# A change to a kernel

A Trainium2 kernel in raw Bass. Each change is traced through the code before it is run; then its result is given, and at the end why.

## The inputs

From the reference program:

~~~python
D_MODEL = 1024
BATCH = 1
SEQ = 512
DEPTH = 1
DEC_BATCH = 8
DEC_SEQ = 1
PAST_LEN = 1024
PAGE_SIZE = 128
HEAD_DIM = 64
POOL_WINDOWS = (2, 4, 8, 16)
POOL_WIDTH = D_MODEL // 4
POOL_GROUP = POOL_WIDTH // len(POOL_WINDOWS)
POOL_STATE = max(POOL_WINDOWS) - 1
NSA_WIDTH = D_MODEL // 2
NSA_HEADS = NSA_WIDTH // HEAD_DIM
NSA_KV_HEADS = 2
NSA_REP = NSA_HEADS // NSA_KV_HEADS
N_BRANCH = 3
CMP_BLOCK = 32
CMP_STRIDE = 16
CMP_HIDDEN = 2 * HEAD_DIM
SEL_BLOCK = 64
SEL_TOPK = 16
CMP_PER_SEL = SEL_BLOCK // CMP_STRIDE
WINDOW = 512
FORCE_BONUS = 1000.0
MEM_LEN = 256
MEM_WIDTH = D_MODEL - POOL_WIDTH - NSA_WIDTH
MEM_HEADS = 4
MEM_HEAD_DIM = MEM_WIDTH // MEM_HEADS
ROPE_DIM = HEAD_DIM // 4
ROPE_THETA = 500000.0
N_EXPERT_GROUPS = 4
EXPERTS_PER_GROUP = 8
TOP_K_INNER = 2
EXPERT_FF = 512
Q_BLOCK = 128
N_KV_SLOTS = 4
NSA_KV_WIDTH = N_BRANCH * 2 * NSA_KV_HEADS * HEAD_DIM
GATE_WIDTH = NSA_HEADS * N_BRANCH
EPS = 1e-6
~~~

The reference program's inputs, by name, type and shape:

~~~text
x_prompt: float32 [1, 512, 1024]
x_sample: float32 [8, 1, 1024]
cache_kv: float32 [1, 80, 128, 4, 2, 64]
cache_win: float32 [1, 8, 512, 2, 2, 64]
state_pool: float32 [1, 8, 15, 256]
cache_mem_kv: float32 [1, 8, 256, 2, 4, 64]
page_table: int32 [8, 8]
mem_prompt: float32 [1, 256, 1024]
g_attn: float32 [1, 1024]
w_in: float32 [1, 1024, 1816]
g_q: float32 [1, 64]
g_k: float32 [1, 3, 64]
pe_cmp: float32 [1, 2, 32, 64]
w_cmp1: float32 [1, 2, 2048, 128]
w_cmp2: float32 [1, 2, 128, 64]
w_pool: float32 [1, 4, 64, 64]
s_pool: float32 [1, 256]
g_mem: float32 [1, 1024]
w_mem_kv: float32 [1, 1024, 512]
g_mq: float32 [1, 64]
g_mk: float32 [1, 64]
g_mix: float32 [1, 1024]
w_out: float32 [1, 1024, 1024]
g_ffn: float32 [1, 1024]
w_router1: float32 [1, 1024, 4]
b_router1: float32 [1, 4]
w_router2: float32 [1, 1024, 4, 8]
b_router2: float32 [1, 4, 8]
w_gate: float32 [1, 4, 8, 1024, 512]
w_up: float32 [1, 4, 8, 1024, 512]
w_down: float32 [1, 4, 8, 512, 1024]
~~~

## The kernel

This version passes the check below. Parts that the changes do not touch are left out, as marked.

~~~python
from contextlib import ExitStack
import concourse.bass as bass
from concourse import mybir
F32 = mybir.dt.float32
BF16 = mybir.dt.bfloat16
I32 = mybir.dt.int32
U32 = mybir.dt.uint32
ALU = mybir.AluOpType
ACT = mybir.ActivationFunctionType
AX = mybir.AxisListType
P = 128
D = 1024
KD = D // P
T = 512
NB = 8
PAST = 1024
PAGE = 128
HD = 64
R, G = 4, 2
# ... lines 20 to 27 left out
TILES = T // P
ROWS = [P] * TILES + [NB]
NC_P = T // 16 - 1
NC_S = PAST // 16 - 1
NSEQ = NB + 1
N_ITEMS = 2 + TILES + 1
ORDER = [0, 1, NB] + list(range(2, NB))
HALVES = [(s, hf) for s in ORDER for hf in range(2 if s < NB else 1)]
KP = ORDER.index(NB)
U0, Q0, K0, M0, V0, G0 = 0, 256, 768, 1152, 1408, 1792
ZW = 1816
ZC = ZW // 4
NG = (V0 - Q0) // HD
# ... lines 41 to 43 left out
KF = FF // P
CAP = 64
NTOK = T + NB
NOVER = (2 * NTOK) // (CAP + 1)
NTILE = NEXP + NOVER
QMAX = (NTOK - 1) // CAP
UNIT = KD * FF
HALF = UNIT // 2
RING = 11
PARTS = 4 * KD * CAP + 2 * FF + D
# ... lines 54 to 66 left out
C_EI = C_E8 + 8
C_TOK = C_EI + 64
C_CAP = C_TOK + TILES + 1
C_SEL = C_CAP + QMAX
C_HALF = C_SEL + 16 * NB
C_LAST = C_HALF + 1
C_SLOT = C_LAST + 1
CW = C_SLOT + CAP
# ... lines 75 to 77 left out
ROUTE = [(TILES + 1) * n for n in (36, 72, NEXP, 2 * NEXP, 2 * NEXP, 2 * NEXP, 2 * CAP)]
# ... lines 79 to 83 left out
def constants():
# ... lines 85 to 100 left out
    for w, win in enumerate(WINDOWS):
# ... lines 102 to 104 left out
        before = ((tout + P - tin < win) & (tout + P - tin > 0)) / np.float32(win)
        first = ((tin <= tout) & (tout - tin < win)) / np.minimum(tout + 1, win).astype(np.float32) - eye
        for j, m in enumerate((own, before, first)):
# ... lines 108 to 123 left out
    c[:, C_CAP:C_CAP + QMAX] = CAP * np.arange(1, QMAX + 1)
    c[:, C_TOK:C_TOK + 5] = i[:, None] + P * np.arange(5)[None, :]
    c[:, C_HALF] = i >= CAP
    rank = np.arange(CAP)
    turn, at = rank // 16, rank % 16
    c[:, C_SLOT + 32 * (turn // 2) + turn % 2 + 2 * np.where(turn % 2 == 0, at, 15 - at)] = rank
    c[:, C_LAST] = np.where(i % CAP == 0, NTOK - 1, FAR)
# ... lines 131 to 135 left out
class Chain:
    def __init__(self, eng, sem):
        self.eng, self.sem, self.n = eng, sem, 0
    def then(self, ins):
        self.n += 1
        ins.then_inc(self.sem, 1)
        self.eng.wait_ge(self.sem, self.n)
class Kernel:
    def __init__(self, nc, ins, outs):
        self.nc, self.ins, self.outs = nc, ins, outs
        self.stack = ExitStack()
        self.n_sems, self.stage_sems = 0, []
    def sb(self, name, shape, dt=F32, stack=None):
        return (stack or self.stack).enter_context(self.nc.sbuf_tensor(name, shape, dt))
    def sem(self, name, stack):
        self.n_sems += 1
        s = self.nc.alloc_semaphore(f"{name}_{self.n_sems}")
        if stack is not self.stack:
            self.stage_sems.append(s)
        return s
# ... lines 156 to 161 left out
    def c(self, at, n, rows=P):
        return self.consts[0:rows, at:at + n]
    def front_parts(self, sizes):
        parts, at = [], 0
        for n in sizes:
            parts.append(self.front[:, at:at + n])
            at += n
        return parts
    def project(self):
        nc, I, O = self.nc, self.ins, self.outs
        st = ExitStack()
        first, sample = 2, 3
# ... lines 174 to 186 left out
        w_mem = self.raw[:, 2:4, :, :, :].rearrange("p s a b c -> p (s a b) c")
        xin2 = self.xg
        xin = [xin2[:, 0, :], xin2[:, 1, :], self.w_b[:, 6 * ZW:6 * ZW + D], self.raw[:, 0, 1, :, :].rearrange("p b c -> p (b c)"),
               xbuf[:, 0:D], xbuf[:, D:2 * D], xbuf[:, 2 * D:3 * D]]
        at = 6 * ZW + D + n_items * NG + 2 * KD
        xTs = self.w_b[:, at:at + KD * NB].rearrange("p (k n) -> p k n", k=KD)
        gstat = self.w_b[:, 6 * ZW + D:6 * ZW + D + n_items * NG].rearrange("p (t n) -> p t n", n=NG)
        g_cols = self.w_b[:, 6 * ZW + D + n_items * NG:6 * ZW + D + n_items * NG + 2 * KD].rearrange("p (j k) -> p j k", j=2)
        S = lambda n: self.sem(n, st)
        ident_in, consts_in, gains_in, head_in = S("ident_in"), S("consts_in"), S("gains_in"), S("head_in")
        win_in, wmem_in = [S(f"win_in{j}") for j in range(4)], [S(f"wmem_in{j}") for j in range(2)]
        x_in = [S(f"x_in{j}") for j in range(len(xin))]
        dve_step = S("dve_step")
        rstd_ready, row_scaled, xT_in_psum, xT_ready, z_in_psum, z_ready = (S(n) for n in (
            "rstd_ready", "row_scaled", "xT_in_psum", "xT_ready", "z_in_psum", "z_ready"))
        ms_ready, rms_ready, sq_ready, gms_ready, grms_ready, z_done, stored = (S(n) for n in (
# ... lines 203 to 205 left out
        self.kv_stored = S("kv_stored")
        self.norm_done, self.turned_x, self.z_made, self.z_kept, self.heads_done, self.stored = ms_ready, xT_in_psum, z_in_psum, z_ready, z_done, stored
        memz = self.raw[:, 0, 0, :, :]
        xs = [I["mem"][j * P:(j + 1) * P, :] for j in range(2)] + [I["x"][t * P:t * P + ROWS[t], :] for t in tile_of[first:]]
        def zt(t):
            return memz[:, t, :] if t < first else z[:, tile_of[t], :]
        def turned_rows(t):
            return xTs if t == sample else xT[:, slot[t], :, :]
        def groups(t):
            return (0, MH) if t < first else (Q0, NG)
        chunks = [1, 1] + [4] * (TILES + 1)
        self.z_chunks = sum(chunks)
        self.heads_all = N_ITEMS + 1
        done = lambda t: sum(chunks[:t])
        def in_psum(t, a):
            if t < first:
                return pz[:, t, :]
            return self.ps[32 * a:32 * a + NB, 6 + a // 2, 0:ZC] if t == sample else pz[:, a, 0:ZC]
        def sync(sp):
# ... lines 225 to 227 left out
            sp.dma_start(self.consts[:, C_ID:C_ID + P], I["consts"][:, C_ID:C_ID + P]).then_inc(ident_in, 16)
            for j in range(2):
                sp.dma_start(w_mem[:, 4 * j:4 * j + 4, :], I["w_mem"].rearrange("(p k) n -> p k n", k=KD)[:, 4 * j:4 * j + 4, :]).then_inc(wmem_in[j], 16)
                load_x(j + 1)
            for j in range(4):
                sp.dma_start(early[:, 2 * j:2 * j + 2, :] if j < 3 else late[:, :, :], I["w_in"].rearrange("(p k) n -> p k n", k=KD)[:, 2 * j:2 * j + 2, :]).then_inc(win_in[j], 16)
                if j == 0:
                    sp.dma_start(g_head[:, :], I["g_head"].partition_broadcast(P)).then_inc(head_in, 16)
# ... lines 236 to 238 left out
            sp.dma_start(self.consts[:, C_CAUS:CW], I["consts"][:, C_CAUS:CW]).then_inc(consts_in, 16)
            load_x(5)
            load_x(6)
            for j in range(2):
                sp.wait_ge(z_done, j + 1)
                sp.dma_start(O["mem_p"][j * P:(j + 1) * P, :], memz[:, j, :]).then_inc(stored, 16)
# ... lines 245 to 250 stand in the diff
                self.load_half(sp, i)
            sp.dma_start(self.w1[:, :, :, :], I["w_cmp1"].rearrange("q (l p) n -> p q l n", p=P)).then_inc(self.w1_in, 16)
            sp.dma_start(self.pe_pos[:, :, :], I["pe"]).then_inc(self.w1_in, 16)
            for i in range(2, 4):
                self.load_half(sp, i)
            k3 = lambda t, r: z[0:r, t, K0:K0 + 384].rearrange("p (b c) -> p b c", b=3)
            v3 = lambda t, r: z[0:r, t, V0:V0 + 384].rearrange("p (b c) -> p b c", b=3)
            for n in range(first, n_items):
# ... lines 259 to 261 left out
                if t < TILES:
                    kv, win, at, kv_stored = O["kv_p"], O["win_p"], t * P, self.kv_stored
                else:
                    kv, win, at, kv_stored = O["kv_s"], None, 0, stored
                dst = kv[at:at + r, :].rearrange("p (b s c) -> p b s c", b=2, s=2)
                sp.dma_start(dst[:, :, 0, :], k3(t, r)[:, 0:2, :]).then_inc(kv_stored, 16)
                sp.wait_ge(z_ready, done(n + 1))
                sp.dma_start(dst[:, :, 1, :], v3(t, r)[:, 0:2, :]).then_inc(kv_stored, 16)
                if t < TILES:
                    sp.dma_start(win[at:at + r, 0:128], k3(t, r)[:, 2, :]).then_inc(stored, 16)
                    sp.dma_start(win[at:at + r, 128:256], v3(t, r)[:, 2, :]).then_inc(stored, 16)
# ... lines 273 to 279 left out
        def gpsimd(pool):
            pool.wait_ge(win_in[3], 16)
            src = I["cache_win"].rearrange("(b n) c -> b (n c)", b=NB)
            dst = O["win_s"].rearrange("(b n) c -> b (n c)", b=NB)
            w = (T - 1) * 256
            pool.dma_start(dst[:, 0:w].rearrange("b (a n) -> b a n", a=7), src[:, 256:256 + w].rearrange("b (a n) -> b a n", a=7)).then_inc(self.moved, 16)
            src = I["state_pool"].rearrange("(b n) c -> b (n c)", b=NB)
            dst = O["pool_s"].rearrange("(b n) c -> b (n c)", b=NB)
            pool.dma_start(dst[:, 0:(STATE - 1) * 256], src[:, 256:STATE * 256]).then_inc(self.moved, 16)
        def vector(dve):
# ... lines 290 to 298 left out
            def take_x(t):
# ... lines 300 to 305 left out
                nc.vector.tensor_tensor(turned_rows(t)[:, :, 0:r], pt[:, :, 0:r], g_cols[:, 1 if t < first else 0, :].unsqueeze(2).broadcast_to([P, KD, r]),
                                        ALU.mult).then_inc(xT_ready, 1)
            def heads(t, lo, hi, part):
                r, n = rows[t], hi - lo
                at, w = groups(t)[0] + lo * HD, n * HD
                buf = zt(t)[0:r, at:at + w]
# ... lines 312 to 321 left out
                last = nc.vector.tensor_tensor(buf, buf, g_head[0:r, V0 - Q0:V0 - Q0 + w] if t < first else g_head[0:r, lo * HD:hi * HD], ALU.mult)
                if t < first or lo > 0:
# ... lines 324 to 330 left out
                if t == first:
# ... lines 332 to 336 left out
                nc.vector.tensor_tensor(x1, rot[:, 0, :, :], rot[:, 1, :, :], ALU.subtract)
# ... lines 338 to 350 left out
        def scalar(act):
            act.dma_start(g_cols[:, :, :], I["g_rows"].rearrange("j (p k) -> p j k", k=KD)).then_inc(gains_in, 16)
# ... lines 353 to 355 left out
            def keep(t, a):
                act.wait_ge(z_in_psum, done(t) + a + 1)
                dst = memz[:, t, :] if t < first else zt(t)[0:rows[t], a * ZC:(a + 1) * ZC]
# ... lines 359 to 362 left out
            def squares(t, lo, hi, part):
                r, at = rows[t], groups(t)[0]
                if t >= 2 and lo == 0:
                    act.wait_ge(z_done, t - 1)
                nc.scalar.activation(junk[0:r, t % 2, lo * HD:hi * HD], zt(t)[0:r, at + lo * HD:at + hi * HD], ACT.Square).then_inc(sq_ready, 1)
# ... lines 368 to 400 left out
        def tensor(pe):
# ... lines 402 to 412 left out
            def bank_free(t, a):
                if t == first and a < 2:
                    pe.wait_ge(z_ready, a + 1)
                if t > sample:
                    pe.wait_ge(z_ready, done(first if t == sample + 1 else t - 1) + a + 1)
            def product(t, a, k):
                r = rows[t]
                rhs = w_in[k][:, a * ZC:(a + 1) * ZC] if t >= first else w_mem[:, k, :]
# ... lines 421 to 425 left out
            for t in range(n_items):
                if first < t < n_items - 1:
                    turn(t + 1)
                pe.wait_ge(xT_ready, t + 1)
                if t < first:
# ... lines 431 to 436 left out
                elif t == first or t == sample:
                    for a in range(4):
                        bank_free(t, a)
                    for k in range(KD):
                        if t == first and k % 2 == 0:
# ... lines 442 to 444 left out
                        if t == first and k == 5:
                            turn(t + 1)
                else:
                    for a in range(chunks[t]):
                        bank_free(t, a)
                        for k in range(KD):
                            product(t, a, k)
        st.close()
# ... lines 453 to 458 stand in the diff
                sp.dma_start(dst[:, c, :, 0:256], self.outs["kv_p"][256 * c:256 * c + 256, 0:256].rearrange("(p t) c -> p t c", t=2)).then_inc(self.kv_in[i % 4], 16)
            return
        src = self.ins["cache_kv"].rearrange("(g p t) c -> g p (t c)", p=64, t=2)
        for pg in range(4):
            at = sp.value_load(self.pages[0:1, bass.ds(s * NB + 4 * hf + pg, 1)], min_val=0, max_val=src.shape[0] - 1)
# ... lines 464 to 476 stand in the diff
        S = lambda n: self.sem(n, st)
        raw, w1 = self.raw, self.w1
        kvc = self.xg.rearrange("p u (c a t d) -> p u c a t d", c=2, a=4, t=2)
        NG3 = 3 * G * NC_S
        xk, KsT, KwT, KmT, gxk, _, xv, gxv, _, Q, Qm, w2, w2pad, imp, scb, sst, kTn, gat, g64, hbias, zb, _, winK, memK = self.front_parts(
            (3072, 1024, 512, 512, NG3, 182, 3072, NG3, 290, NB * 72, 2 * NB * 36, 128, 256, 96, 64, 16, 16, 24, 3, 2, 256, 35, 1024, 1024))
        XT = [a.rearrange("p (s g r m) -> p s g r m", s=3, g=G, r=8) for a in (xk, xv)]
# ... lines 484 to 496 left out
        wk_in, mk_in = self.wk_in, self.mk_in = tuple([S(f"{n}_in{j}") for j in range(2)] for n in ("wk", "mk"))
        v_in, w_in_, zeroed, steps_d, vs_ready, xt_cleared, pe_ready = (S(n) for n in (
            "v_in", "cmp_w_in", "zeroed", "stream_dve", "vs_ready", "xt_cleared", "pe_ready"))
        small_in_psum, q_ready, turned, out_a, out_d, sorted_ = (S(n) for n in (
            "small_in_psum", "q_ready", "turned", "out_a", "out_d", "sorted"))
        hid_in_psum, hx_ready, he_ready, gel_ready, kc_in_psum, vc_in_psum, kc_ready, vc_ready = (S(n) for n in (
            "hid_in_psum", "hx_ready", "he_ready", "gel_ready", "kc_in_psum", "vc_in_psum", "kc_ready", "vc_ready"))
        gate_out, gate_in, gclamp, gexp, gsig = (S(n) for n in ("gate_out", "gate_in", "gclamp", "gexp", "gsig"))
# ... lines 505 to 511 stand in the diff
        smp = TILES
        units = {s: 8 if s < NB else 2 for s in ORDER}
        first = {s: sum(units[r] for r in ORDER[:j]) for j, s in enumerate(ORDER)}
        NUNIT = sum(units.values())
        half_of = {h: i for i, h in enumerate(HALVES)}
        slot_of = {s: j % 3 for j, s in enumerate(ORDER)}
# ... lines 518 to 521 left out
        def after_half(i):
            s, hf = HALVES[i]
            return first[s] + (2 if s == NB else 5 + hf)
        def half_free(eng, i):
            eng.wait_ge(sorted_, i + 1)
            eng.wait_ge(vs_ready, sum(s < NB for s, _ in HALVES[:i + 1]))
            eng.wait_ge(turned, after_half(i))
        late = self.w_a[:, 2048:6144]
        Vm = [self.w_a[:, at:at + 2048].rearrange("p (b j d) -> p b j d", b=4, j=2) for at in (6144, 0)]
# ... lines 531 to 541 left out
        def vector(dve):
            ch = Chain(dve, steps_d)
            def out(s):
                for u in range(1, units[s], 2):
                    dve.wait_ge(turned, first[s] + u + 1)
                    src = ps[:, bank_of[first[s] + u], :]
                    if u < 4:
                        dst = XT[u % 2][:, slot_of[s], :, :, 32 * (u // 2):32 * (u // 2) + 32]
                        src = src.rearrange("p (g m r) -> p g r m", g=G, r=8)
                    else:
                        dst = KsT[:, 512:1024] if u == 5 else KmT[:, :, :].rearrange("p a n -> p (a n)")
                    nc.vector.tensor_copy(dst, src).then_inc(out_d, 1)
            def gelu(j, q):
                dve.wait_ge(hid_in_psum, 2 * j + q + 1)
                if j == 0:
                    at = (2 * G) * NC_S + NC_P + 1
                    ch.then(nc.vector.tensor_copy(hbias[:, q:q + 1], ps[:, 6 + q, at:at + 1]))
# ... lines 559 to 593 left out
            def peak(j, rows, src, mark):
                ch.then(nc.vector.tensor_reduce(sst[0:rows, j, 0:1], src, AX.X, ALU.max))
# ... lines 596 to 623 left out
            dve.wait_ge(win_taken, 2)
            peak(2, 64, swb[:, 1:513], "wmax")
            keep_k(2)
            dve.wait_ge(sel_taken, 4)
# ... lines 628 to 660 left out
            gelu(2, 1)
            keep_v(2)
            dve.wait_ge(o_in_psum, 4)
            nc.vector.tensor_copy(oa, win0[:, 0:256]).then_inc(oT_ready, 1)
            dve.wait_ge(os_in_psum, 1)
            nc.vector.tensor_copy(self.o_s[:, 0:512], ps[0:NB, 4, :])
        def sync(sp):
# ... lines 668 to 681 stand in the diff
                for b in range(4):
                    sp.dma_start(Vm[u][:, b, :, :], srcm[4 * u + b, :, :, 256:512]).then_inc(v_in, 16)
            sp.wait_ge(self.stored, 16 * (2 + 2 * TILES + 5 + 1))
        def gpsimd(pool):
            def take_kv(i):
                for c in range(2):
                    ins = nc.gpsimd.tensor_copy(kvc[:, i % 2, c, :, :, :], raw[:, i % 4, c, :, 0:256].rearrange("p t (a d) -> p a t d", a=4))
                ins.then_inc(sorted_, 1)
            def take_vs(i):
                s, hf = HALVES[i]
                if s < NB:
                    nc.gpsimd.tensor_copy(Vs[:, s, 2 * hf:2 * hf + 2, :, :].rearrange("p c t d -> p (c t) d"),
                                          raw[:, i % 4, :, :, 384:512].rearrange("p c t d -> p (c t) d")).then_inc(vs_ready, 1)
            pool.wait_ge(self.turned_x, 2)
            pool.wait_ge(self.norm_done, 2)
# ... lines 697 to 702 stand in the diff
            nc.gpsimd.memset(Q, 0.0).then_inc(zeroed, 1)
            nc.gpsimd.memset(Qm[:, :, :], 0.0).then_inc(zeroed, 1)
            nc.gpsimd.memset(w2pad[:, :, :], 0.0).then_inc(zeroed, 1)
            nc.gpsimd.memset(scb[:, :], 0.0).then_inc(zeroed, 1)
            nc.gpsimd.memset(imp[:, :, :], 0.0).then_inc(zeroed, 1)
            def sort(i):
                s, hf = HALVES[i]
                self.half_in(pool, i)
                r, h = HALVES[i - 2]
# ... lines 712 to 717 stand in the diff
            pool.wait_ge(self.heads_done, self.heads_all)
            for q in range(2):
                nc.gpsimd.memset(XT[q][:, 2, :, :, 32:64], 0.0).then_inc(xt_cleared, 1)
            pool.wait_ge(xt_cleared, 2)
            pool.wait_ge(self.w1_in, 32)
            for q in range(2):
                nc.gpsimd.tensor_copy(XT[q][:, 2, 0, :, 32:34], self.pe_pos[:, q, :].rearrange("p (a r) -> p r a", r=8)).then_inc(pe_ready, 1)
# ... lines 725 to 738 stand in the diff
            def out(s):
                for u in range(0, units[s], 2):
                    act.wait_ge(turned, first[s] + u + 1)
                    src = ps[:, bank_of[first[s] + u], :]
                    if u < 4:
                        dst = XT[u % 2][:, slot_of[s], :, :, 32 * (u // 2):32 * (u // 2) + 32]
                        src = src.rearrange("p (g m r) -> p g r m", g=G, r=8)
                    else:
                        dst = KsT[:, 0:512] if u == 4 else KwT[:, :]
                    nc.scalar.copy(dst, src).then_inc(out_a, 1)
                if s + 2 < NB:
                    act.wait_ge(turned, first[s] + 8)
# ... lines 751 to 768 left out
            for g in range(2):
                nc.scalar.copy(swb[32 * g:32 * g + 32, 1:512], ps[64:96, g, 1:512]).then_inc(win_taken, 1)
# ... lines 771 to 773 left out
            for g in range(2):
                for hf in range(2):
                    nc.scalar.copy(ssb[32 * g:32 * g + 32, 512 * hf:512 * hf + 512], ps[32 * hf:32 * hf + 32, g, :]).then_inc(sel_taken, 1)
# ... lines 777 to 798 left out
        def tensor(pe):
            ident = lambda n, at=0: self.consts[at:at + n, C_ID + at:C_ID + at + n]
            def turn(s, u):
                n = first[s] + u
# ... lines 803 to 805 left out
                if u < 4:
                    i = half_of[s, u // 2]
                    pe.wait_ge(sorted_, i + 1)
                    for c in range(4):
                        src = kvc[:, i % 2, c % 2, 2 * (u % 2) + c // 2, :, :].rearrange("p t d -> p (t d)")
                        ins = nc.tensor.transpose(dst[:, 128 * c:128 * c + 128], src, ident(P))
                elif u < 6:
                    i = half_of[s, u - 4]
                    for c in range(4):
                        ins = nc.tensor.transpose(dst[:, 128 * c:128 * c + 128], raw[:, i % 4, c // 2, c % 2, 256:384], ident(P))
# ... lines 816 to 823 left out
                ins.then_inc(turned, 1)
# ... lines 825 to 832 left out
            def compress(j, q, taps):
                if taps[0] == 0:
                    last = ORDER[3 * j + 2]
                    upto = first[last] + min(4, units[last])
                    pe.wait_ge(out_a, upto // 2)
                    pe.wait_ge(out_d, upto // 2)
                    if j == 0:
                        pe.wait_ge(self.w1_in, 32)
# ... lines 841 to 850 left out
            def score(s, part):
                g = s // 4
                q = Q[:, 64 * s + 32 * g:64 * s + 32 * g + 32]
                if part == 1:
                    if s == 0:
                        pe.wait_ge(q_ready, 1)
                    pe.wait_ge(out_a, (first[s] + 8) // 2)
                    pe.wait_ge(out_d, (first[s] + 8) // 2)
# ... lines 859 to 927 left out
            pe.wait_ge(sel_taken, 4)
            nc.tensor.matmul(ps[:, 0, :], zb2[0:1, 0:128], zb2[0:1, :], start=True, stop=False, skip_group_check=True)
            at = lambda b, n: slice(32 * (b % 4), 32 * (b % 4) + n)
            heads = lambda b: slice(8 * b, 8 * b + 8)
            o = lambda b: win0[at(b, 8), 128 * (b // 4):128 * (b // 4) + 128]
# ... lines 933 to 944 left out
            for j in range(2):
                for b in range(NB):
                    ins = nc.tensor.matmul(ps[at(b, 4), 0, 256 * (b // 4):256 * (b // 4) + 256], pTm[:, j, 4 * b:4 * b + 4], Vm[b // 4][:, b % 4, j, :], **add)
# ... lines 948 to 964 left out
            for n, (src, bank, wide) in ((1, (om, 5, 256)), (0, (oa, 4, 128))):
# ... lines 966 to 969 left out
                for c in range(H if n == 0 else MH):
                    for u in range(2):
                        v = src[:, wide * u + (64 * (c % 2) if n == 0 else 64 * c):][:, 0:64]
# ... lines 973 to 1000 left out
    def alloc_mix(self):
# ... lines 1002 to 1018 left out
        self.bands_in, self.mix_consts_in, self.cols_in, self.wout_in = (self.sem(n, self.stack) for n in ("bands_in", "mix_consts_in", "cols_in", "wout_in"))
        self.x4_in = [self.sem(f"x4_in{j}", self.stack) for j in range(TILES + 1)]
        self.rows4 = [self.xin4[:, 0, :], self.xin4[:, 1, :], self.xg[:, 0, :], self.xg[:, 1, :], self.bands[:, 0:D]]
    def kept(self):
        keep, NT = self.spare[:, HALF:], TILES + 1
        one, total, rank, pw, row = (keep[:, sum(KEEP[:j]):sum(KEEP[:j + 1])] for j in range(5))
        return one.rearrange("p (t k e) -> p t k e", t=NT, k=2), total, rank, pw.rearrange("p (t k) -> p t k", t=NT), row
    def load_mix(self, sp):
        I = self.ins
        sp.dma_start(self.w_pool, I["w_pool"].rearrange("(a p) d -> p a d", a=2)).then_inc(self.mix_consts_in, 16)
        sp.dma_start(self.state[0:NB * STATE, :], I["state_pool"]).then_inc(self.mix_consts_in, 16)
        with self.nc.allow_non_contiguous_dma("1280 gains"):
            for a, n, src in ((KD, 2, 2 * D), (0, KD, 0)):
                sp.dma_start(self.cols[:, a:a + n], I["mix_rows"][src:src + n * P].rearrange("(k p) -> p k", p=P)).then_inc(self.cols_in, 16)
        for i in range(2):
            sp.dma_start(self.rows4[i], I["x"][OUT_ORDER[i] * P:OUT_ORDER[i] * P + P, :]).then_inc(self.x4_in[i], 16)
        sp.dma_start(self.rows_g, I["mix_rows"][D:].partition_broadcast(P)).then_inc(self.wout_in, 16)
        for j in range(2):
            sp.dma_start(self.w_out[:, 4 * j:4 * j + 4, :], I["w_out"].rearrange("(k p) n -> p k n", k=KD)[:, 4 * j:4 * j + 4, :]).then_inc(self.wout_in, 16)
        sp.dma_start(self.w_router, I["w_router"].rearrange("(p k) n -> p k n", k=KD)).then_inc(self.wout_in, 16)
    def attend(self):
        nc, I, O = self.nc, self.ins, self.outs
        st = ExitStack()
        S = lambda n: self.sem(n, st)
# ... lines 1043 to 1057 left out
        (mz_in, gclamp, gexp, steps, turned, out_a, out_d) = (S(n) for n in (
            "mz_in", "gate_clamped", "gate_exp", "attend_dve", "qk_turned", "qk_out_a", "qk_out_d"))
        (scores, peaks, exps, factors, weighed, weighed_d, p_turned, p_turned_d, pT_a, pT_d, valued, o_out) = (S(n) for n in (
            "scores", "peaks", "exps", "factors", "weighed", "weighed_d", "p_turned", "p_turned_d", "pT_a", "pT_d", "valued", "o_out"))
        (r_in_psum, rT_a, rT_d, y_in_psum, y_out, y_squared, s_in_psum, os_out, rs_out, ys_in_psum, ys_out) = (S(n) for n in (
            "r_in_psum", "rT_a", "rT_d", "y_in_psum", "y_out", "y_squared", "s_in_psum", "os_out", "rs_out", "ys_in_psum", "ys_out"))
        (squared, ssq_in_psum, ms_ready, root_ready, inverted, scaled, normed, piece_in_psum, piece_out, gained) = (S(n) for n in (
# ... lines 1065 to 1099 left out
        misc_before = lambda v: sum(at < v for at in misc_at.values())
        misc_in = lambda v: [m for m in misc if misc_at[m] == v]
        ended = lambda v: sum(e < v for e in end_of)
        squares = (1, 0, 2, 3, 4)
        pieces = [m for m in misc if m not in ("turn", "y", "ssq0", "ssq1", "ssq2", "ssq3")]
        def misc_read(eng, n):
            use = misc[n - 1] if n else None
            if use == "turn":
                eng.wait_ge(os_out, 1)
            elif use == "y":
                eng.wait_ge(ys_out, 1)
            elif use in pieces:
                eng.wait_ge(piece_out, pieces.index(use) + 1)
            elif use:
                eng.wait_ge(ms_ready, squares.index(int(use[3])) + 2)
        def shape(u):
            t, kind, rs = units[u]
            return {"cmp": (4, NC_P, 32), "mem": (2, MEM, MEM)}.get(kind, (len(rs), (t + 1) * P, (t + 1) * P))
        def view(a, u):
            n, w, s = shape(u)
            return a[:, :, 0:n * s].rearrange("p j (n s) -> p j n s", n=n)[:, :, :, 0:w]
        def prob(u):
            t, kind, rs = units[u]
            n, w, s = shape(u)
# ... lines 1124 to 1135 left out
        def sync(sp):
            sp.dma_start(self.bands, I["bands"]).then_inc(self.bands_in, 16)
# ... lines 1138 to 1174 left out
        def tensor(pe):
            for n, (srcs, _) in enumerate(pre):
# ... lines 1177 to 1180 left out
                for c, src in enumerate(srcs):
                    ins = nc.tensor.transpose(ps[:, 4 + n % 2, 128 * c:128 * c + 128], src, ident)
                ins.then_inc(turned, 1)
# ... lines 1184 to 1350 left out
        def vector(dve):
            ch = Chain(dve, steps)
            nc.vector.tensor_scalar(gate[:, :, :], z[:, 0:TILES, G0:G0 + 24], -80.0, None, ALU.max).then_inc(gclamp, 1)
            for n in range(1, len(pre), 2):
                dve.wait_ge(turned, n + 1)
# ... lines 1356 to 1448 left out
            def take_piece(i, c):
                at = slice(half * c, half * c + half)
# ... lines 1451 to 1453 left out
                nc.vector.tensor_tensor(self.rows4[i][:, at], ps[:, 7, half:2 * half], self.rows4[i][:, at], ALU.add).then_inc(piece_out, 1)
# ... lines 1455 to 1501 left out
        def scalar(act):
            act.wait_ge(gclamp, 1)
            nc.scalar.activation(gate[:, :, :], gate[:, :, :], ACT.Exp, scale=-1.0).then_inc(gexp, 1)
            for n in range(0, len(pre), 2):
                act.wait_ge(turned, n + 1)
# ... lines 1507 to 1588 left out
    def mix(self):
        nc, I, O = self.nc, self.ins, self.outs
        st = ExitStack()
        S = lambda n: self.sem(n, st)
# ... lines 1593 to 1601 left out
        room, at = self.front[:, 4 * D + KD * NTOK:], 0
# ... lines 1603 to 1618 left out
        def sync(sp):
            sp.wait_ge(valued, NV)
            for i in range(2, NT):
                t = OUT_ORDER[i]
                sp.dma_start(xin[i][0:ROWS[t], :], I["x"][t * P:t * P + ROWS[t], :]).then_inc(x_in[i], 16)
# ... lines 1624 to 1760 left out
        def vector(dve, last_scale):
# ... lines 1762 to 1764 left out
            def first_top(dst, src, order, n, tmp):
                wide = lambda a: a.broadcast_to([P, NT, n])
                ranks = wide(self.c(order, n).unsqueeze(1))
                ch.then(nc.vector.tensor_reduce(tmp[:, :, 0:1], src, AX.X, ALU.max))
                ch.then(nc.vector.tensor_tensor(dst, src, wide(tmp[:, :, 0:1]), ALU.is_equal))
# ... lines 1770 to 1837 left out
            ch.then(nc.vector.tensor_tensor(f(0, 4), L[:, :, 0:4], f(48, 1).broadcast_to([P, NT, 4]), ALU.subtract))
# ... lines 1839 to 1844 left out
            nc.vector.tensor_tensor(f(4, 1), f(52, 1), f(50, 1), ALU.subtract).then_inc(lclear, 1)
# ... lines 1846 to 1853 left out
            for k in range(2):
                nc.vector.scalar_tensor_tensor(hot_tok[:, :, k, :], self.c(C_TOK, NT).unsqueeze(2).broadcast_to([P, NT, NEXP]), -float(FAR), one[:, :, k, :], ALU.add, ALU.mult)
# ... lines 1856 to 1858 left out
            nc.vector.tensor_tensor(slot_hot, rank.unsqueeze(2).broadcast_to([P, 2 * NT, CAP]),
                                    self.c(C_SLOT, CAP).unsqueeze(1).broadcast_to([P, 2 * NT, CAP]), ALU.is_equal).then_inc(hot_ready, 1)
# ... lines 1861 to 1868 left out
            ch.then(nc.vector.tensor_scalar(row, ps[:, 0, 0:NEXP], float(FAR), self.c(C_LAST, 1), ALU.add, ALU.min))
            for a in range(2):
                half = slice(CAP * a, CAP * a + CAP)
                ins = nc.vector.tensor_copy(self.pairs[half, :], row[half, a:NEXP:2])
            ins.then_inc(table_ready, 1)
            nc.vector.tensor_scalar(self.halves[:, 0:NEXP], row, 2.0, self.c(C_HALF, 1), ALU.mult, ALU.add)
# ... lines 1875 to 1881 left out
            ch.then(nc.vector.tensor_scalar(self.slot_w[:, 0:NEXP], ps[:, 1, 0:NEXP], 0.5, None, ALU.mult))
# ... lines 1883 to 1919 left out
    def load_unit(self, sp, u, parts=(0, 1)):
        n, m = u // 3, u % 3
        if m < 2:
            src = self.ins[("w_gate", "w_up")[m]].rearrange("(e p k) f -> e p k f", p=P, k=KD)[n]
            for j in parts:
                sp.dma_start(self.gate_or_up(u, j), src[:, 4 * j:4 * j + 4, :]).then_inc(self.unit_in[j][u % RING], 16)
        else:
            src = self.ins["w_down"].rearrange("(e h p j) d -> e p h j d", h=2, p=P, j=KF // 2)[n]
            for j in parts:
                sp.dma_start(self.down_half(u, j), src[:, j, :, :]).then_inc(self.unit_in[j][u % RING], 16)
    def gather(self, pool, p):
        pool.indirect_dma_start(out=self.xg[:, p % 2, :], out_offset=None, in_=self.hn_dram,
                                in_offset=bass.IndirectOffsetOnAxis(ap=self.pairs[:, p:p + 1].bitcast(U32), axis=0),
                                bounds_check=NTOK - 1, oob_is_err=False).then_inc(self.xg_in[p % 2], 16)
    def experts(self):
        nc, I, O = self.nc, self.ins, self.outs
        st = ExitStack()
        S = lambda n: self.sem(n, st)
        ps, xg, xg_in, unit_in = self.ps, self.xg, self.xg_in, self.unit_in
        FH = FF // 2
        _, _, xT, gc, hh, yb = self.front_parts((UNIT, UNIT, 4 * KD * CAP, 2 * FH, 2 * FH, D))
        hT = self.c(C_CAUS, KF * CAP)
# ... lines 1942 to 1944 left out
        (x_turned, xT_ready, gate_done, up_done, ge_ready, hh_ready, h_turned, hT_ready, y_in_psum, y_copied, y_out, steps) = (
            S(n) for n in ("x_turned", "xTe_ready", "gate_done", "up_done", "ge_ready", "hh_ready",
# ... lines 1947 to 1949 left out
        first_half = S("first_half")
        uses = [(0, 0), (0, 1)] + [(n + d, m) for n in range(NEXP) for d, m in ((1, 0), (1, 1), (0, 2)) if n + d < NEXP]
        place = {3 * n + m: i for i, (n, m) in enumerate(uses)}
        (tile_free, o_w_in, o_xg_in, o_x_turned, o_xT, o_gate_up, o_ge, o_a1, o_hh, o_h_turned, o_hT, o_y_psum, o_y_ready, o_y_out) = (
            S(n) for n in ("tile_free", "o_w_in", "o_xg_in", "o_x_turned", "o_xT", "o_gate_up", "o_ge", "o_a1",
                           "o_hh", "o_h_turned", "o_hT", "o_y_psum", "o_y_ready", "o_y_out"))
        o_hot_ready, o_table_in_psum, o_tables_ready = (S(n) for n in ("o_hot_ready", "o_table_in_psum", "o_tables_ready"))
        NT = TILES + 1
        o_sizes = [2 * NT * NEXP, 2 * NT * CAP, 4 * NT * NOVER, NEXP * QMAX, 3 * NEXP, 60, NOVER, NOVER * NEXP]
        o_prod, o_slot_hot, o_tile_hot, o_many, o_scan, o_place, o_row, o_last = (self.w_b[:, sum(o_sizes[:j]):sum(o_sizes[:j + 1])] for j in range(8))
        o_slot_hot = o_slot_hot.rearrange("p (n s) -> p n s", s=CAP)
        o_tile_hot = o_tile_hot.rearrange("p (n m s) -> p n m s", m=2, s=NOVER)
        o_x = xT[:, 0, 0:4, :].rearrange("p k s -> p (k s)").rearrange("p (k s) -> p k s", s=CAP)
        def needed(eng):
            return eng.If(eng.value_load(self.n_over[0:1, 0:1], min_val=0, max_val=NOVER) > 0)
        def scatter(pool, n, slot, sem):
            pool.indirect_dma_start(out=rows, out_offset=bass.IndirectOffsetOnAxis(ap=self.halves[:, n:n + 1].bitcast(U32), axis=0),
                                    in_=yb[:, slot, :], in_offset=None, bounds_check=2 * NTOK - 1, oob_is_err=False,
                                    compute_op=ALU.add).then_inc(sem, 16)
        def sync(sp):
# ... lines 1970 to 1978 left out
            with needed(sp):
                sp.wait_ge(y_in_psum, 2 * NEXP)
                vg, vu = (I[w].rearrange("(e p k) f -> e p k f", p=P, k=KD) for w in ("w_gate", "w_up"))
                vd = I["w_down"].rearrange("(e h p j) d -> e p h j d", h=2, p=P, j=KF // 2)
                with sp.Fori(0, NOVER) as j:
                    sp.wait_ge(tile_free, j + 1)
                    e = sp.value_load(self.over_e[0:1, bass.ds(j, 1)], min_val=0, max_val=NEXP - 1)
                    for u, v in enumerate((vg, vu)):
                        sp.dma_start(self.w_a[:, UNIT * u:UNIT * u + UNIT].rearrange("p (k f) -> p k f", k=KD), v[bass.ds(e, 1), :, :, :].rearrange("e p k f -> (e p) k f")).then_inc(o_w_in, 16)
                    sp.dma_start(self.w_a[:, 2 * UNIT:3 * UNIT].rearrange("p (h j d) -> p h j d", h=2, d=D), vd[bass.ds(e, 1), :, :, :, :].rearrange("e p h j d -> (e p) h j d")).then_inc(o_w_in, 16)
        def gpsimd(pool):
# ... lines 1990 to 2000 left out
            with needed(pool):
# ... lines 2002 to 2006 left out
                for j in range(NOVER):
                    n = NEXP + j
                    pool.indirect_dma_start(out=xg[0:CAP, 0, :], out_offset=None, in_=self.hn_dram,
                                            in_offset=bass.IndirectOffsetOnAxis(ap=self.over_rows[:, j:j + 1].bitcast(U32), axis=0),
                                            bounds_check=NTOK - 1, oob_is_err=False).then_inc(o_xg_in, 16)
# ... lines 2012 to 2016 left out
        def tensor(pe):
            def turn(out, rows, chunks):
                m, w = rows.shape
                ident = self.consts[0:m, C_ID:C_ID + m]
                for k in range(chunks):
                    dst, src = ps[:, out, m * k:m * k + m], rows[:, k:w:chunks]
                    if k == 0:
                        ins = nc.tensor.matmul(dst, src, ident, start=True, stop=True)
                    else:
                        ins = nc.tensor.transpose(dst, src, ident)
# ... lines 2027 to 2029 left out
            def gate_up(n):
                pe.wait_ge(xT_ready, n // 2 * 2 + 2)
                slot = n % 2
                for m, bank, done in ((0, slot, gate_done), (1, 2 + slot, up_done)):
                    w = [self.gate_or_up(3 * n + m, j) for j in range(2)]
                    for k in range(KD):
                        if k % 4 == 0:
                            arrived(3 * n + m, k // 4)
                        for h in range(2):
                            ins = nc.tensor.matmul(ps[h * CAP:h * CAP + CAP, bank, 0:FH], xT[:, n // 2 % 2, k, CAP * slot:CAP * slot + CAP], w[k // 4][:, k % 4, h * FH:h * FH + FH],
# ... lines 2040 to 2052 left out
            def down(n):
# ... lines 2054 to 2057 left out
                for k in range(KF):
# ... lines 2059 to 2061 left out
                    for a in range(2):
                        ins = nc.tensor.matmul(ps[a * CAP:a * CAP + CAP, 6 + n % 2, :], hT[:, j, h * CAP:h * CAP + CAP], wd[h][:, j, 512 * a:512 * a + 512],
# ... lines 2064 to 2081 left out
            with needed(pe):
                pe.wait_ge(y_copied, NEXP)
                pe.wait_ge(o_hot_ready, 1)
                for n in range(2 * NT):
                    r = ROWS[n // 2]
                    for a in range(2):
                        ins = nc.tensor.matmul(ps[CAP * a:CAP * a + CAP, 0, 0:2 * NOVER], o_slot_hot[0:r, n, :], o_tile_hot[0:r, n, :, :].rearrange("p m s -> p (m s)"),
                                               start=(n == 0), stop=(n == 2 * NT - 1))
                ins.then_inc(o_table_in_psum, 1)
                with pe.Fori(0, NOVER) as j:
                    pe.wait_ge(o_xg_in, j * 16 + 16)
                    turn(4, xg[0:CAP, 0, :], KD).then_inc(o_x_turned, 1)
                    pe.wait_ge(o_xT, j + 1)
                    pe.wait_ge(o_w_in, j * 48 + 48)
                    for u in range(2):
                        for k in range(KD):
                            for h in range(2):
                                ins = nc.tensor.matmul(ps[h * CAP:h * CAP + CAP, 2 * u, 0:FH], o_x[:, k, :], self.gate_or_up(u, k // 4)[:, k % 4, h * FH:h * FH + FH],
# ... lines 2100 to 2104 left out
                    for k in range(KF):
                        h, i = k // (KF // 2), k % (KF // 2)
                        for a in range(2):
                            ins = nc.tensor.matmul(ps[a * CAP:a * CAP + CAP, 6, :], hT[:, i, h * CAP:h * CAP + CAP], self.down_half(2, h)[:, i, 512 * a:512 * a + 512],
                                                   start=(k == 0), stop=(k == KF - 1))
                    ins.then_inc(o_y_psum, 1)
        def vector(dve):
# ... lines 2112 to 2115 left out
            def act_fn(n):
                slot = n % 2
                g, u = ps[0:2 * CAP, slot, 0:FH], ps[0:2 * CAP, 2 + slot, 0:FH]
# ... lines 2119 to 2122 left out
            def take_h(n):
                dve.wait_ge(h_turned, n + 1)
                nc.vector.tensor_copy(hT[:, :, :].rearrange("p k s -> p (k s)"), ps[:, 5, 0:KF * CAP]).then_inc(hT_ready, 1)
# ... lines 2126 to 2132 left out
            with needed(dve):
# ... lines 2134 to 2155 left out
                ch.then(nc.vector.tensor_scalar(self.over_e[:, :], o_row[0:1, :], float(NEXP - 1), None, ALU.min))
                ch.then(nc.vector.tensor_tensor(b, a, over, ALU.subtract))
# ... lines 2158 to 2163 left out
                ch.then(nc.vector.scalar_tensor_tensor(slot, full, -float(CAP), rank, ALU.mult, ALU.add))
                ch.then(nc.vector.tensor_tensor(tile, full, base, ALU.add))
                ch.then(nc.vector.scalar_tensor_tensor(tile, full, 1.0, tile, ALU.min, ALU.mult))
                ch.then(nc.vector.tensor_tensor(o_slot_hot, slot.unsqueeze(2).broadcast_to([P, 2 * NT, CAP]),
                                                self.c(C_SLOT, CAP).unsqueeze(1).broadcast_to([P, 2 * NT, CAP]), ALU.is_equal))
# ... lines 2169 to 2172 left out
                for k in range(2):
                    ins = nc.vector.scalar_tensor_tensor(hot[:, k:2 * NT:2, :], self.c(C_TOK, NT).unsqueeze(2).broadcast_to([P, NT, NOVER]), -float(FAR), hot[:, k:2 * NT:2, :], ALU.add, ALU.mult)
                ins.then_inc(o_hot_ready, 1)
                dve.wait_ge(o_table_in_psum, 1)
                ch.then(nc.vector.tensor_scalar(o_row, ps[:, 0, 0:NOVER], float(FAR), self.c(C_LAST, 1), ALU.add, ALU.min))
                nc.vector.tensor_copy(self.over_rows[:, :], o_row[0:CAP, :])
                nc.vector.tensor_scalar(self.halves[:, NEXP:NTILE], o_row, 2.0, self.c(C_HALF, 1), ALU.mult, ALU.add)
                nc.vector.tensor_scalar(self.slot_w[:, NEXP:NTILE], ps[:, 0, NOVER:2 * NOVER], 0.5, None, ALU.mult).then_inc(o_tables_ready, 1)
                with dve.Fori(0, NOVER) as j:
                    g, u, v = ps[:, 0, 0:FH], ps[:, 2, 0:FH], gc[:, 0, :]
                    dve.wait_ge(o_x_turned, j + 1)
                    nc.vector.tensor_copy(o_x.rearrange("p k s -> p (k s)"), ps[:, 4, 0:KD * CAP]).then_inc(o_xT, 1)
# ... lines 2185 to 2190 left out
                    nc.vector.tensor_copy(hT[:, :, :].rearrange("p k s -> p (k s)"), ps[:, 5, 0:KF * CAP]).then_inc(o_hT, 1)
        def scalar(act):
            def tanh(n):
# ... lines 2194 to 2196 left out
                nc.scalar.activation(gc[:, n % 2, :], ps[0:2 * CAP, n % 2, 0:FH], ACT.Tanh, scale=0.5).then_inc(ge_ready, 1)
            def take_y(n):
# ... lines 2199 to 2201 left out
                nc.scalar.activation(yb[:, n % 2, :], ps[0:2 * CAP, 6 + n % 2, :], ACT.Copy, scale=self.slot_w[:, n:n + 1]).then_inc(y_copied, 1)
# ... lines 2203 to 2207 left out
            with needed(act):
                act.wait_ge(y_out, 16 * NEXP)
                with act.Fori(0, NOVER) as j:
# ... lines 2211 to 2213 left out
                    nc.scalar.activation(yb[:, 0, :], ps[:, 6, :], ACT.Copy, scale=self.slot_w[:, bass.ds(j + NEXP, 1)]).then_inc(o_y_ready, 1)
        return st, (sync, gpsimd, vector, scalar, tensor)
    def run(self):
        nc = self.nc
        sb = self.sb
        with self.stack:
            self.moved = self.sem("moved", self.stack)
            self.pages = sb("pages", [1, NB * NB], I32)
            self.pe_pos = sb("pe_pos", [P, 2, 16])
            self.w_a = sb("w_a", [P, 3 * KD * FF])
            self.w_b = sb("w_b", [P, 3 * KD * FF])
            self.raw = self.w_a[:, 0:8192].rearrange("p (s a b c) -> p s a b c", s=4, a=2, b=2)
            self.w1 = self.w_a[:, 8192:12288].rearrange("p (q l n) -> p q l n", q=2, l=16)
# ... lines 2227 to 2233 stand in the diff
            self.gate_dram = nc.dram_tensor("gate_dram", [NB, 24], F32).ap()
            self.hn_dram = nc.dram_tensor("hn_dram", [NTOK, D], F32).ap()
            self.consts = sb("consts", [P, CW])
            self.pairs = sb("pairs", [P, NEXP // 2], I32)
# ... lines 2238 to 2243 stand in the diff
            self.spare = sb("spare", [P, NSEQ * 192 + 768])
            self.os_buf = self.spare[:, NSEQ * 192:]
            self.o_s = self.os_buf[0:NB, :]
            self.kcv = self.spare[:, 0:NSEQ * 192]
            self.kcT = self.kcv[:, 0:NSEQ * 64].rearrange("p (s n) -> p s n", s=NSEQ)
            self.vc = self.kcv[0:64, NSEQ * 64:].rearrange("p (s n) -> p s n", s=NSEQ)
            room = sb("room", [P, FRONT + (TILES + 1) * ZW])
            self.front = room[:, 0:FRONT]
            self.z = room[:, FRONT:].rearrange("p (t c) -> p t c", c=ZW)
            halves = lambda a: [a[:, 0:HALF], a[:, HALF:UNIT]]
            late = 2 * UNIT + PARTS
            self.units = [halves(w[:, UNIT * j:UNIT * j + UNIT]) for w in (self.w_a, self.w_b) for j in range(3)]
            self.units += [halves(room[:, at:at + UNIT]) for at in (late + HALF, late + HALF + UNIT, 0, UNIT)]
# ... lines 2257 to 2259 left out
def kernel(**inputs):
# ... lines 2261 to 2273 left out
    arrays = {
# ... lines 2275 to 2282 left out
        "cache_kv": f["cache_kv"][0].reshape(-1, 512),
# ... lines 2284 to 2286 left out
        "page_table": f["page_table"].reshape(1, -1).astype(np.int32),
# ... lines 2288 to 2302 left out
    ins = {k: nc.dram_tensor(f"in_{k}", v.shape, mybir.dt.from_np(v.dtype), kind="ExternalInput").ap() for k, v in arrays.items()}
    outs = {k: nc.dram_tensor(f"out_{k}", s, F32, kind="ExternalOutput").ap() for k, s in shapes.items()}
# ... lines 2305 to 2312 left out
~~~

## The check

Each version is built for the chip and then run in the instruction-level simulator with its race detector on. The run must end, and the outputs must be finite and agree with the reference within bounds. A version can fail by a data race, a semaphore race, a deadlock, NaN or inf, wrong values, a read of memory that it has not written, or a refusal by the build. The simulator fills memory that was never written with NaN and refuses most reads of bytes that still belong to an earlier tile.

## Change 1, to the kernel above

~~~diff
--- before.py
+++ after.py
@@ -245,6 +245,9 @@
             sp.wait_ge(stored, 32)
             sp.dma_start(self.pages[:, :], I["page_table"]).then_inc(self.pages_in, 16)
             sp.wait_ge(self.pages_in, 16)
+            with nc.allow_non_contiguous_dma("64 page numbers"):
+                for b in range(2):
+                    sp.dma_start(self.page_rows[CAP * b:CAP * b + CAP, :], I["page_table"].rearrange("o (c b) -> (o b) c", b=2)[b].partition_broadcast(CAP)).then_inc(self.page_of_in, 16)
             sp.wait_ge(z_in_psum, 2)
             sp.wait_ge(xT_in_psum, sample + 1)
             for i in range(2):
@@ -453,6 +456,7 @@
         return sync, gpsimd, vector, scalar, tensor
     def load_half(self, sp, i):
         s, hf = HALVES[i]
+        assert i < 4 or s == NB
         dst = self.raw[:, i % 4, :, :, :]
         if s == NB:
             for c in range(2):
@@ -464,13 +468,24 @@
             half = slice(64 * (pg % 2), 64 * (pg % 2) + 64)
             sp.dma_start(dst[half, pg // 2, :, :].rearrange("p t c -> p (t c)"),
                          src[bass.ds(at, 1), :, :].rearrange("g p c -> (g p) c")).then_inc(self.kv_in[i % 4], 16)
+    def gather_half(self, pool, i):
+        s, hf = HALVES[i]
+        src = self.ins["cache_kv"].rearrange("(n t) c -> n (t c)", t=2)
+        for c in range(2):
+            at = 4 * s + 2 * hf + c
+            pool.indirect_dma_start(out=self.raw[:, i % 4, c, :, :].rearrange("p t c -> p (t c)"), out_offset=None, in_=src,
+                                    in_offset=bass.IndirectOffsetOnAxis(ap=self.page_rows[:, at:at + 1].bitcast(U32), axis=0),
+                                    bounds_check=src.shape[0] - 1, oob_is_err=False).then_inc(self.gathered[i % 4], 16)
     def load_new_keys(self, act, b):
         srcw = self.ins["cache_win"].rearrange("(b p j) c -> b p j c", b=NB, j=4)
         srcm = self.ins["cache_mem"].rearrange("(b p j) c -> b p j c", b=NB, j=2)
         act.dma_start(self.winK[:, b % 2, :, :], srcw[b, :, :, 0:128]).then_inc(self.wk_in[b % 2], 16)
         act.dma_start(self.memK[:, b % 2, :, :], srcm[b, :, :, 0:256]).then_inc(self.mk_in[b % 2], 16)
     def half_in(self, eng, i):
-        eng.wait_ge(self.kv_in[i % 4], sum(32 if HALVES[j][0] == NB else 64 for j in range(i % 4, i + 1, 4)))
+        if i < 4 or HALVES[i][0] == NB:
+            eng.wait_ge(self.kv_in[i % 4], 64 if i < 4 else 96)
+        else:
+            eng.wait_ge(self.gathered[i % 4], 32 * sum(HALVES[j][0] != NB for j in range(i % 4 + 4, i + 1, 4)))
     def stream(self):
         nc, I, O = self.nc, self.ins, self.outs
         st = ExitStack()
@@ -505,7 +520,7 @@
         om_in_psum, om_ready = S("om_in_psum"), S("om_ready")
         scored, cs_in_psum, ec, pc, imp_in_psum, es, ps_ready, pT_in_psum, pT_ready, o_in_psum, oT_ready, os_in_psum = (S(n) for n in (
             "scored", "cs_in_psum", "ec", "pc", "imp_in_psum", "es", "ps_ready", "pT_in_psum", "pT_ready", "o_in_psum", "oT_ready", "os_in_psum"))
-        win_taken, sel_taken = S("win_taken"), S("sel_taken")
+        win_taken, sel_taken, page_known = S("win_taken"), S("sel_taken"), S("page_known")
         ps, z = self.ps, self.z
         win0, misc, hid, cmp_ = ps[:, 2, :], ps[:, 3, :], ps[:, 6, :], ps[:, 7, :]
         kcT, vc = self.kcT, self.vc
@@ -668,14 +683,14 @@
             sp.wait_ge(self.turned_x, N_ITEMS)
             sp.wait_ge(self.norm_done, N_ITEMS)
             sp.dma_start(w2[:, :, :], I["w_cmp2"].rearrange("q p n -> p q n")).then_inc(w_in_, 16)
-            for i in range(4, len(HALVES)):
-                half_free(sp, i - 4)
-                if HALVES[i][0] == NB:
-                    sp.wait_ge(self.kv_stored, 16 * 2 * TILES)
-                self.load_half(sp, i)
+            i = half_of[NB, 0]
+            half_free(sp, i - 4)
+            sp.wait_ge(self.kv_stored, 16 * 2 * TILES)
+            self.load_half(sp, i)
             srcw = I["cache_win"].rearrange("(b p j) c -> b p j c", b=NB, j=4)
             srcm = I["cache_mem"].rearrange("(b p j) c -> b p j c", b=NB, j=2)
             for b in range(NB):
+                sp.wait_ge(turned, first[min(b + 4, NB - 1)])
                 sp.dma_start(Vw[:, b, :, :], srcw[b, :, :, 128:256]).then_inc(v_in, 16)
             for u in range(2):
                 half_free(sp, len(HALVES) - 2 + u)
@@ -697,6 +712,11 @@
             for i in range(2):
                 self.half_in(pool, i)
                 take_kv(i)
+            pool.wait_ge(self.page_of_in, 32)
+            nc.gpsimd.tensor_scalar(self.page_at[:, :], self.page_rows[:, :], self.c(C_HALF, 1), float(CAP), ALU.subtract, ALU.mult).then_inc(page_known, 1)
+            pool.wait_ge(page_known, 1)
+            nc.gpsimd.tensor_scalar(self.page_rows[:, :], self.page_at[:, :], self.c(C_TOK, 1), None, ALU.add).then_inc(page_known, 1)
+            pool.wait_ge(page_known, 2)
             pool.wait_ge(self.turned_x, N_ITEMS)
             pool.wait_ge(self.norm_done, N_ITEMS)
             nc.gpsimd.memset(zb, 0.0).then_inc(zeroed, 1)
@@ -712,6 +732,9 @@
                 pool.wait_ge(turned, first[r] + 2 * h + 2)
                 take_kv(i)
                 take_vs(i)
+            def ask(i):
+                half_free(pool, i - 4)
+                self.gather_half(pool, i)
             pool.wait_ge(self.z_made, self.z_chunks)
             for i in range(2):
                 take_vs(i)
@@ -725,14 +748,19 @@
             sort(2)
             pool.wait_ge(gsig, 1)
             pool.dma_start(self.gate_dram, gat[:, :]).then_inc(gate_out, 16)
-            for i in range(3, 6):
+            sort(3)
+            ask(5)
+            for i in range(4, 6):
                 sort(i)
+                ask(i + 2)
             pool.wait_ge(gate_out, 16)
             with nc.allow_non_contiguous_dma("192 gates"):
                 for b in range(NB):
                     pool.dma_start(g64[H * b:H * b + H, :], self.gate_dram[b].rearrange("(q c) -> c q", q=3)).then_inc(gate_in, 16)
             for i in range(6, len(HALVES)):
                 sort(i)
+                if i + 2 < len(HALVES):
+                    ask(i + 2)
             pool.wait_ge(turned, NUNIT)
             nc.gpsimd.memset(zb2, 0.0).then_inc(zeroed, 1)
         def scalar(act):
@@ -2227,7 +2255,8 @@
             self.kv_in = [self.sem(f"kv_in{j}", self.stack) for j in range(4)]
             self.unit_in = [[self.sem(f"unit_in{j}_{h}", self.stack) for j in range(RING)] for h in range(2)]
             self.xg_in = [self.sem(f"xg_in{j}", self.stack) for j in range(2)]
-            self.pages_in, self.w1_in = self.sem("pages_in", self.stack), self.sem("w1_in", self.stack)
+            self.pages_in, self.w1_in, self.page_of_in = (self.sem(n, self.stack) for n in ("pages_in", "w1_in", "page_of_in"))
+            self.gathered = [self.sem(f"gathered{j}", self.stack) for j in range(4)]
             self.ps = self.stack.enter_context(nc.psum_tensor("ps", [P, 8, 512], F32))
             self.pz = self.ps[:, 0:4, :]
             self.pt = self.ps[:, 4:6, :].rearrange("p a (k t) -> p (a k) t", t=P)
@@ -2238,6 +2267,7 @@
             self.over_rows = sb("over_rows", [CAP, NOVER], I32)
             self.halves = sb("halves", [P, NTILE], I32)
             self.slot_w = sb("slot_w", [P, NTILE])
+            self.page_rows, self.page_at = self.halves[:, 0:NB * NB // 2], self.slot_w[:, 0:NB * NB // 2]
             self.xg = sb("xg", [P, 2, D])
             self.over_e = sb("over_e", [1, NOVER], I32)
             self.n_over = sb("n_over", [1, 1], I32)
~~~

### Trace

1. The diff, hunk by hunk.
- `project.sync`: two new DMAs load `page_table` into `page_rows`, +16 each on `page_of_in`.
- `load_half`: an assert, `i < 4 or s == NB`.
- New `gather_half`: two indirect DMAs into `raw[:, i % 4, c]`, indexed by `page_rows`, +16 each on `gathered[i % 4]`.
- `half_in`: waits on `kv_in` or `gathered`, with new counts.
- New semaphore `page_known`.
- Stream `sync`: loads only the `NB` half; a new wait on `turned` before each `Vw` load.
- Stream `gpsimd`: two `tensor_scalar`s turn pages into rows; new `ask`; `ask(5)`, then `ask(i + 2)` after each `sort(i)`.
- `run`: `page_of_in`, `gathered`; `page_rows` and `page_at` alias columns 0:32 of `halves` (I32) and `slot_w` (F32).

2. The halves. `ORDER = [0, 1, 8, 2, ..., 7]`, so `HALVES` is 0:(0,0), 1:(0,1), 2:(1,0), 3:(1,1), 4:(8,0), 5:(2,0), 6:(2,1), up to 16:(7,1): 17 entries. `first` is 0:0, 1:8, 8:16, 2:18, 3:26, 4:34, 5:42, 6:50, 7:58, and `NUNIT` is 66. `load_half` is now called with 0 to 3 and 4, so the assert holds.

3. Page load. The table is [1, 64]. The view `(o b) c` with b = 2 gives row b, column c = `table[2c + b]`, 32 columns. Partitions 0:64 get b = 0, 64:128 get b = 1; all 128 × 32 entries are written. `NTILE` = 32 + 1040 // 65 = 48 if `NEXP` is 32, so 32 columns fit. Each DMA moves 64 × 32 single elements, far below the 65,535 descriptors per engine that the Trainium skill, "DMA: Bandwidth & Descriptors", gives as the limit. Both sides are int32, so no cast is asked of SP. The pool waits for 32, the total of the only two increments.

4. Row arithmetic. As printed, the operands are `page_rows`, `C_HALF`, `float(CAP)`, subtract, mult: `page_at = (page − half) · 64`, with half = 1 for partitions ≥ 64. Then `page_rows = page_at + C_TOK[:, 0]`, which is p. For p < 64 the row is 64·page + p. For p ≥ 64 it is 64·page − 64 + p = 64·page + (p − 64). `src` has rows of two tokens (1024 floats), 64 rows to a page of 128 tokens, so both cases select row p mod 64 of the page. The values are small integers, exact in fp32.

5. Does the column pick the old page? Old: `pages[8s + 4hf + pg]` went to partition half `pg % 2`, chunk `pg // 2`, that is pg = 2c + b. New: column `at = 4s + 2hf + c`, entry `table[2·at + b]` = `table[8s + 4hf + 2c + b]`. Same page. For i = 16, c = 1: at = 31, the last column. The destination `raw[:, slot, c]` is [128, 2·512], matching a source row.

6. Ordering of the two pool instructions. `page_known` 1 separates the read of `page_rows` from its overwrite and the write of `page_at` from its read; `page_known` 2 precedes every gather. Are `consts[C_HALF]` and `consts[C_TOK]` loaded when the pool reads them? The load signals `consts_in`, and the pool has no printed wait on it. The pool has waited on `half_in(0)` and `half_in(1)`. SP issues those loads after `sp.wait_ge(z_done, 1)` and `(z_done, 2)`, increments of the vector `heads`. Whether the vector engine waits on `consts_in` before these increments lies in lines 290 to 350, which are left out. The consts DMA is issued after all `w_in` loads, and items 0 and 1 (`t < first`) take no rotation branch by the printed `if t < first or lo > 0`, so their `z_done` need not follow `consts_in`. `kv_in` and `page_of_in` come from later DMAs on the same SP queue, but the same skill page says completion is not FIFO per issuing engine. The printed lines give no edge from `consts_in` to this read.

7. The placement sharpens step 6. The new block stands before `pool.wait_ge(self.turned_x, N_ITEMS)` and `norm_done`. Among its known predecessors: `turned_x` 2, `norm_done` 2, and through SP `stored` 32, `pages_in` 16, `z_in_psum` 2, `xT_in_psum` 4. The last means x of item 3 was transposed, which needs `ident_in`, `x_in[3]` and row scaling; `turn(t + 1)` comes at k == 5 of item 2, after `win_in[2]`. The `ident_in`, `x_in[3]` and `win_in[2]` DMAs are issued before the consts DMA. None of these printed edges passes through `consts_in`. The first visible need of the large constant block is the rotation in `heads` under `t == first`, after item 2's products, which is later than all these points. An early vector wait on `consts_in` would stall the first items behind the `w_in` loads, against the purpose of the separate `ident_in`; the line itself is not printed.

8. `half_in` counts. Slots 0 to 3 first: four DMAs, 64. i = 4: slot 0, 64 + 32 = 96. i = 5: range(5, 6, 4) gives 32 on `gathered[1]`. i = 8: j = 4, 8, with 4 excluded, 32. i = 12: 64. i = 16: 96. i = 13: j = 5, 9, 13, 96. Each gather into a slot is issued after `half_free(i − 4)`, which follows `sort(i − 4)` and its wait on the earlier total, so no count can be filled by a later pair.

9. Can `ask` block the pool for ever? `ask(5)` after `sort(3)` needs `sorted_` 2, `vs_ready` 2, `turned` ≥ 6; `sort(3)` already waited for 4, and units 4 and 5 read raw slots 0 and 1. `ask(6)` after `sort(4)` needs `turned` ≥ 13, units of sequence 1, needing sorts 2 and 3. `ask(8)` needs 18, the NB half, sorted at 4. `ask(16)` after `sort(14)` frees half 12 = (5,1), `turned` ≥ 48. Each needs only sorts already issued. Units 6 and 7 depend on key loads from ACT, not on the pool. Asks cover 5 to 16, each once.

10. Removed SP loop. It carried `half_free(sp, i − 4)` up to half 12, `turned` ≥ 48, before the `Vw` loads. Now `Vw[0]` waits for `turned` ≥ 34, `Vw[1]` 42, `Vw[2]` 50, the rest 58. Whether `Vw` overlays memory in use until 48 depends on lines 484 to 496, left out; `late = w_a[:, 2048:6144]` is raw slots 1 and 2, so the question is real if `Vw` derives from it, but the old code also loaded `Vw` while slots 1 and 2 held halves 13 and 14, so `Vw` cannot lie there. `Vm` loads keep their `half_free`.

11. Aliases. `halves` and `slot_w` are rewritten in `mix` and `experts`, long after the last gather has been awaited in `sort(16)`.

12. Weighing. Indices, counts and progress close. The open access is the pool's read of `C_HALF` and `C_TOK` against the `consts_in` DMA: no printed wait orders it, and it comes before the waits on `N_ITEMS`. In time the load has probably landed, so values would be right, but the race detector judges ordering. The forecast is a data race on `consts`, with a pass as the alternative should an omitted wait supply the edge.

Verdict before the run: it fails with a data race (chance of passing: 42 in 100).

### Result

The version passed the check. It also gave the right result on a Trainium2 chip.

## Why change 1 passed

A near version failed with a data race:

~~~text
RaceCondition: Single-core race (core 0)
WRITE(w_a) without proper synchronization with prior op READ(w_a) which is Pool instruction #32, but this WRITE is only synchronized with Pool instructions through #31. The current op is SDMA packets on SWDGE queue 0 (qPoolDynamic) engines 0,1,2,3,4,5,6,7,8,9,10,11,12,13,14,15 (#7 on engine 0).
Prior Instruction I-846 :  PL TensorCopy out=[dt.float32@w_b_set+1536:[[12288, 128], [1, 512]]] in=[dt.float32@w_a_set+6528:[[12288, 128], [512, 4], [1, 128]]]  update:S[vs_ready_77]++1
[cut]
~~~

From that version to this one:

~~~diff
--- before.py
+++ after.py
@@ -734,5 +734,5 @@
                 take_vs(i)
             def ask(i):
-                pool.wait_ge(turned, after_half(i - 4))
+                half_free(pool, i - 4)
                 self.gather_half(pool, i)
             pool.wait_ge(self.z_made, self.z_chunks)
~~~

The riskiest new access is the gather's write over a `raw` slot that the pool's own copies read. `half_free(pool, i - 4)` in `ask` orders it; the same call stood on SP before the change.

In the message, read offset 6528 = 3·2048 + 384 with `vs_ready++` is slot 3, columns 384:512: likely `take_vs(3)`, with `gather_half(pool, 7)` as the write. The near `ask(7)` waited only for `turned` ≥ 14. That reaches the pool through PE's wait on `sorted_` 4, which is `take_kv(3)`, matching "through #31". `take_vs(3)` is the next instruction, #32. `half_free(pool, 3)` adds `vs_ready` ≥ 4, exactly that copy's increment.

The rule stands in the message and in the Trainium skill, "GPSIMD Engine Reference": a Pool instruction's completion holds back what waits on its semaphore, not the next Pool instruction. The two sources agree. The near version on a chip: not run.

The trace in hindsight. Step 6 went wrong at "the same skill page says completion is not FIFO per issuing engine". In the Trainium skill, "DMA: Bandwidth & Descriptors", that warning concerns a later DMA on fewer engines. The same passage says that each engine consumes descriptors in ring order and that its increment lands only after its earlier writes. Step 6 never counted engines. The `kv_in` page loads move 64 partitions from 64 rows, so they use all 16, and SP issues them after the `consts` load. `half_in(pool, 0)` thus likely covers `C_HALF` and `C_TOK`. No run shows whether that edge or an omitted `consts_in` wait satisfied the detector.

Steps 7 and 12 turned "no printed wait" into a fault, though step 6 had called the deciding lines left out. Step 9 listed `vs_ready` only for progress, never as the guard of gather against `take_vs`. Step 10 excluded only raw slots 1 and 2 for `Vw`. The counts recheck correctly.

To carry over. When a buffer refill moves onto the Pool queue, check that a wait or an explicit drain covers every Pool copy that reads the slot, not only those that a downstream engine's count covers. Before calling two DMAs of one queue unordered, count the engines of the later one.
